# Two-layer trunk: attention mixer, gated delta scan, top-two expert layer

A Trainium2 kernel in Tile, and a series of changes to it. Each change is traced through the code, then its result is given.

The kernel runs a layer with attention, pooling and a feed-forward block, then a layer that projects queries, keys, values and gates, scans them in two directions and ends in a routed expert layer. Products that need precision use a high and a low `F32R` part in `mm3` on the tensor engine; the vector and scalar engines do the elementwise work between PSUM and SBUF, and GPSIMD works on SBUF alone. The scan layer is written as Python generators, which `weave` and `staggered` interleave and `run` drains, so the order of their `next` calls is the order of the code. Tiles come from rotating pools: `w2` with `NW` slots, `u2` with `NU` slots, `psA` and `psB` with four banks each, and `hp` with two slots per tag. Tile derives semaphore waits from the reads and writes of these tiles and frees a slot after its tile's last access.

## The inputs

The reference program's inputs, by name, type and shape:

~~~text
x: float32 [1, 256, 1024]
c: float32 [1, 1024]
ctx: float32 [1, 256, 1024]
c_ctx: float32 [1024]
l0_mod_w: float32 [1024, 6144]
l0_mod_b: float32 [6144]
l0_mix_pre: float32 [1024]
l0_mix_post: float32 [1024]
l0_ffn_pre: float32 [1024]
l0_ffn_post: float32 [1024]
l0_w_in: float32 [1024, 1280]
l0_pool_w: float32 [4, 128, 128]
l0_pool_scale: float32 [512]
l0_sinks: float32 [8]
l0_w_out: float32 [1024, 1024]
l0_ffn_w1: float32 [1024, 2816]
l0_ffn_w3: float32 [1024, 2816]
l0_ffn_w2: float32 [2816, 1024]
l1_mod_w: float32 [1024, 6144]
l1_mod_b: float32 [6144]
l1_mix_pre: float32 [1024]
l1_mix_post: float32 [1024]
l1_ffn_pre: float32 [1024]
l1_ffn_post: float32 [1024]
l1_w_in: float32 [1024, 4128]
l1_conv_w: float32 [5, 3072]
l1_a_log: float32 [2, 8]
l1_dt_bias: float32 [2, 8]
l1_out_norm: float32 [128]
l1_w_out: float32 [1024, 1024]
l1_router: float32 [1024, 8]
l1_moe_w1: float32 [8, 1024, 3584]
l1_moe_w3: float32 [8, 1024, 3584]
l1_moe_w2: float32 [8, 3584, 1024]
~~~

## The kernel

This version passes the check below. Parts that the changes do not touch are left out, as marked.

~~~python
import math
from contextlib import ExitStack
import numpy as np
import concourse.bass as bass
import concourse.tile as tile
from concourse import mybir
from concourse._compat import with_exitstack
F32 = mybir.dt.float32
F32R = mybir.dt.float32r
I32 = mybir.dt.int32
AF = mybir.ActivationFunctionType
OP = mybir.AluOpType
AX = mybir.AxisListType
P = 128
D = 1024
KD = D // P
SEQ = 256
CTX = 256
T = SEQ + CTX
EPS = 1e-6
FFB = 22
NE = 8
FE = 3584
NCH = FE // 512
HD = 128
NH = 8
BIG = 1e30
CAP = 128
NW = 32
NU = 11
LAG = 2
_CONST_COLS = {}
def _constants():
    p = np.arange(P)
    parts = {}
    parts["ident"] = np.eye(P)
    sel = np.zeros((P, 2, P))
    for r in range(2):
        sel[p % 32 == r, r, :] = 1.0
    parts["sel"] = sel.reshape(P, -1)
    parts["tri"] = (p[:, None] <= p[None, :]).astype(float)
    parts["trir"] = (p[:, None] >= p[None, :]).astype(float)
    parts["tris"] = (p[:, None] < p[None, :]).astype(float)
    parts["iota"] = np.broadcast_to(p[None, :], (P, P)).astype(float)
    parts["m16"] = ((p[:, None] % 32) // 16 == np.arange(32)[None, :] // 16).astype(float)
    parts["expand"] = np.repeat((p[:, None] // 16 == np.arange(8)[None, :]).astype(float), 16, 1)
    parts["m64"] = ((p[:, None] // 64 == p[None, :] // 64) & (p[:, None] // 16 != p[None, :] // 16)).astype(float)
    parts["id16"] = (p[:, None] % 16 == np.arange(16)[None, :]).astype(float)
    parts["ew"] = np.broadcast_to(np.arange(NE, 0, -1.0)[None, :], (P, NE))
    cols, at = [], 0
    for name, a in parts.items():
        a = np.ascontiguousarray(a, np.float32).reshape(P, -1)
        _CONST_COLS[name] = (at, a.shape[1])
        at += a.shape[1]
        cols.append(a)
    return np.concatenate(cols, 1)
def _mixer_constants():
    half = 32
    inv = np.float32(10000.0) ** (-np.arange(0, half, 2, dtype=np.float32) / np.float32(half))
    t = np.arange(SEQ)
    pos = [(t // 64).astype(np.float32), (t % 64).astype(np.float32)]
    cos = np.zeros((P, SEQ), np.float32)
    sin = np.zeros((P, SEQ), np.float32)
    for p in range(P):
        d = p % 64
        f = d % 16
        ang = pos[d // 32] * inv[f]
        cos[p] = np.cos(ang)
        sin[p] = np.sin(ang) * (-1.0 if d % 32 < 16 else 1.0)
    mask = np.zeros((P, 2, SEQ), np.float32)
    for qt in range(2):
# ... lines 72 to 81 left out
_CONSTS = _constants()
_MIXC = _mixer_constants()
def _layout(i):
# ... lines 85 to 106 left out
    w = a["l1_w_in"]
    blocks, taps = [], []
    for h0 in range(0, NH, 2):
        for c in (1, 2, 0, 3):
            for h in (h0, h0 + 1):
                at = c * NH * HD + h * HD
                blocks.append(w[:, at:at + HD].reshape(KD, P, HD).transpose(1, 0, 2))
                if c < 3:
                    taps.append(a["l1_conv_w"][:, at:at + HD].T)
    o["w_qkvz"] = np.stack(blocks, 0).reshape(4, 4, 2, P, 1024).transpose(0, 1, 3, 2, 4).reshape(4, 4, P, 2048)
    o["conv"] = np.stack(taps, 1)
    o["w_ab"] = w[:, 4096:].reshape(KD, P, 32).transpose(1, 0, 2).reshape(P, 256)
    o["a_log"] = a["l1_a_log"].reshape(1, 16)
    o["dt_bias"] = a["l1_dt_bias"].reshape(1, 16)
    o["out_norm"] = a["l1_out_norm"].reshape(HD, 1)
    o["router"] = a["l1_router"].reshape(KD, P, NE).transpose(1, 0, 2)
    for n in ("w1", "w3"):
# ... lines 124 to 131 left out
def trunk(ctx, tc, I, out, dbg=None, stop=None):
    nc = tc.nc
    dbg = dbg or {}
    V, S, G, TE = nc.vector, nc.scalar, nc.gpsimd, nc.tensor
    PSUM = bass.MemoryType.PSUM
    cp = ctx.enter_context(tc.tile_pool(name="cp", bufs=1))
    rawp = ctx.enter_context(tc.tile_pool(name="rawp", bufs=3))
    wp = ctx.enter_context(tc.tile_pool(name="wp", bufs=3))
    sp = ctx.enter_context(tc.tile_pool(name="sp", bufs=4))
    pa = ctx.enter_context(tc.tile_pool(name="pa", bufs=4, space=PSUM))
    pb = ctx.enter_context(tc.tile_pool(name="pb", bufs=4, space=PSUM))
    def psA():
        return pa.tile([P, 512], F32, tag="A", name="psA")
    def psB():
        return pb.tile([P, 512], F32, tag="B", name="psB")
    def f(ap):
        return ap.bitcast(F32)
    def dump(name, ap):
        if name in dbg:
            nc.sync.dma_start(dbg[name], ap)
    S.preload_act_table_set("natural_log_exp_and_others")
    cst = cp.tile([P, _CONSTS.shape[1]], F32, name="cst")
    cT = cp.tile([P, KD, 2], F32, name="cT")
    nc.sync.dma_start(cT, I["cT"])
    def C(name):
        at, n = _CONST_COLS[name]
        return cst[:, at:at + n]
    ident = C("ident")
    sel = C("sel").rearrange("p (r m) -> p r m", r=2)
    eps = cp.tile([P, 1], F32, name="eps")
    V.memset(eps, EPS)
    pre = {}
    for l in ("l0", "l1"):
        pre_ = cp.tile([P, 2, KD], F32, name=f"pre_{l}")
# ... lines 166 to 168 left out
    for l in ("l0", "l1"):
        colm_ = cp.tile([P, 6, KD, 2], F32, name=f"colm_{l}")
        colm[l] = colm_
    def load(src, pool=None):
        t = (pool or rawp).tile([P, 2048], F32, tag="raw", name="raw")
        nc.sync.dma_start(t, src)
        return t
    def split_w(src, n=1024):
        hi = wp.tile([P, n], F32R, tag="whi", name="whi")
        lo = wp.tile([P, n], F32R, tag="wlo", name="wlo")
        S.activation(hi, src, AF.Copy)
        V.tensor_sub(lo, src, f(hi))
        return hi, lo
    def mm3(ps, ah, al, bh, bl, start, stop):
        TE.matmul(ps, ah, bh, start=start, stop=False)
        TE.matmul(ps, ah, bl, start=False, stop=False)
        TE.matmul(ps, al, bh, start=False, stop=stop)
    cs = cp.tile([P, KD, 32], F32, name="cs")
    V.memset(cs, 0.0)
    ce = cp.tile([P, KD, 2], F32, name="ce")
    S.activation(ce, cT, AF.Exp, scale=-1.0)
    V.tensor_scalar(ce, ce, 1.0, None, op0=OP.add)
    V.reciprocal(ce, ce)
    V.tensor_mul(cs[:, :, 0:2], ce, cT)
    AB = {}
    rows = {}
    def rstd_of(ss, n, scale):
        r = sp.tile([P, n], F32, tag=f"rstd{n}", name="rstd")
        S.activation(r, ss, AF.Ln, bias=eps, scale=scale)
        S.activation(r, r, AF.Exp, scale=-0.5)
        return r
    def prenorm_row(x_, w2):
        ss = sp.tile([P, 2], F32, tag="ss2", name="ss2")
# ... lines 202 to 206 left out
        st = sp.tile([P, 1], F32, tag="ss", name="ss")
# ... lines 208 to 212 left out
    def to_hT(xns, streams, ab, hh, hl, w2, c0=0, keep=None):
        A, B = ab
# ... lines 215 to 225 left out
    def post_residual(x_, halves, grow, w2):
        ss = sp.tile([P, 2], F32, tag="ss2", name="ss2")
# ... lines 228 to 232 left out
        st = sp.tile([P, 1], F32, tag="ss", name="ss")
# ... lines 234 to 241 left out
    for t in range(2):
        x_ = cp.tile([P, D], F32, name=f"x{t}")
        xt.append(x_)
    hp = ctx.enter_context(tc.tile_pool(name="hp", bufs=2))
    bts = []
    for i in range(2):
        bt_ = cp.tile([P, 512], F32, name=f"bt{i}")
        G.memset(bt_, 0.0)
        bts.append(bt_)
    glast = cp.tile([P, D], F32, name="glast")
    def hT_tiles(n=T):
        hi, lo = [], []
        for i in range(2):
            a_ = hp.tile([P, KD // 2, n], F32R, tag="hh", name="hh")
            b_ = hp.tile([P, KD // 2, n], F32R, tag="hl", name="hl")
            hi.append(a_)
            lo.append(b_)
        return ([hi[k // 4][:, k % 4, :] for k in range(KD)], [lo[k // 4][:, k % 4, :] for k in range(KD)])
    wk = ExitStack()
    wkp = wk.enter_context(tc.tile_pool(name="wkp", bufs=NW))
    gq = wk.enter_context(tc.tile_pool(name="gq", bufs=2))
    l0 = ExitStack()
    xc = l0.enter_context(tc.tile_pool(name="xc", bufs=1))
    for t in range(2, 4):
        x_ = xc.tile([P, D], F32, name=f"x{t}")
# ... lines 267 to 272 left out
    def w2():
        return wkp.tile([P, 512], F32, tag="w2", name="w2")
    def mod_chunk(l, j):
# ... lines 276 to 297 left out
        else:
# ... lines 299 to 303 left out
            if half == 1 and vec in (1, 4):
                A = cp.tile([P, KD, 2], F32, name=f"A_{l}{vec}")
# ... lines 306 to 309 left out
    with ExitStack() as mx:
        mp = mx.enter_context(tc.tile_pool(name="mp", bufs=1))
        mixc = mp.tile([P, _MIXC.shape[1]], F32, name="mixc")
# ... lines 313 to 317 left out
        poolw = mp.tile([P, 4, P], F32, name="poolw")
        nc.gpsimd.dma_start(poolw, I["pool_w"])
        pools = mp.tile([P, 4], F32, name="pools")
        nc.gpsimd.dma_start(pools, I["pool_s"])
        sinkb = mp.tile([P, 8], F32, name="sinkb")
        nc.gpsimd.dma_start(sinkb, I["sinks"].to_broadcast([P, 8]))
        nsink = mp.tile([P, 8], F32, name="nsink")
# ... lines 325 to 332 left out
        def rope(ps):
            dst = w2()
            sh = mp.tile([P, SEQ], F32, tag="sh", name="sh", bufs=2)
            V.stream_shuffle(sh, ps[:, 0:SEQ], shuf)
            V.tensor_mul(sh, sh, sin)
            V.tensor_mul(dst[:, 0:SEQ], ps[:, 0:SEQ], cos)
            V.tensor_add(dst[:, 0:SEQ], dst[:, 0:SEQ], sh)
            S.activation(dst[:, SEQ:T], ps[:, SEQ:T], AF.Copy)
            return dst
        def pool_mix(g, ps):
            u = mp.tile([P, 2, 272], F32, tag="u", name="u", bufs=1)
# ... lines 344 to 348 left out
            for s in range(g + 1):
                nx = mp.tile([P, 2, 272], F32, tag="us", name="us", bufs=2)
# ... lines 351 to 363 left out
            ed = mp.tile([P, 2, 2, 8], F32, tag="ed", name="ed", bufs=1)
# ... lines 365 to 398 left out
        def pool_out(g):
            ps = psA()
            TE.matmul(ps, poolw[:, g, :], dT[g], start=True, stop=True)
            S.activation(ch[g][:, :], ps, AF.Copy, scale=pools[:, g:g + 1])
            V.scalar_tensor_tensor(cl[g][:, :], ps, pools[:, g:g + 1], f(ch[g][:, :]),
                                   op0=OP.mult, op1=OP.subtract)
        def attend(qt, kv):
# ... lines 406 to 411 left out
            nm = sp.tile([P, 4], F32, tag="nm", name="nm")
            l4 = sp.tile([P, 4], F32, tag="l4", name="l4")
            mx_ = sp.tile([P, 4, 2], F32, tag="mx", name="mx")
# ... lines 415 to 429 left out
            es = sp.tile([P, 4], F32, tag="es", name="es")
# ... lines 431 to 480 left out
    with ExitStack() as fx:
        fp = fx.enter_context(tc.tile_pool(name="fp", bufs=1))
# ... lines 483 to 489 left out
        for fb in range(FFB):
# ... lines 491 to 499 left out
            sg = fp.tile([P, T], F32, tag="sg", name="sg", bufs=2)
# ... lines 501 to 508 left out
    def ffn_down(half):
# ... lines 510 to 513 left out
        for s in range(FFB // 2):
            raw = load(I["ffn2"][s])
            gh = gq.tile([P, 512], F32R, tag="gh", name="gh")
            gl = gq.tile([P, 512], F32R, tag="gl", name="gl")
# ... lines 518 to 530 left out
    def stream_hT(half, ps_of):
        xns = [prenorm_row(xt[2 * half + t], w2) for t in range(2)]
        A, B = AB["l1", 0]
        hi = hp.tile([P, KD, SEQ], F32R, tag="hh", name="jh")
        lo = hp.tile([P, KD, SEQ], F32R, tag="hl", name="jl")
        for k2 in range(KD // 2):
            ps = ps_of()
            hf = w2()
            for j in range(2):
# ... lines 540 to 543 left out
                c = slice(j * SEQ, (j + 1) * SEQ)
                S.activation(hf[:, c], ps[:, c], AF.Identity, bias=B[:, k, half:half + 1], scale=A[:, k, half:half + 1])
            hs = hi[:, 2 * k2:2 * k2 + 2, :].rearrange("p k t -> p (k t)")
            S.activation(hs, hf, AF.Copy)
            V.tensor_sub(lo[:, 2 * k2:2 * k2 + 2, :].rearrange("p k t -> p (k t)"), hf, f(hs))
        return hi, lo
# ... lines 550 to 555 left out
    down = ffn_down(0)
    def weave(main, steps, *others):
        done = [0] * len(others)
        for i, _ in enumerate(main):
            for j, (g_, n) in enumerate(others):
                while done[j] * steps < n * (i + 1):
                    done[j] += 1
                    next(g_, None)
                    yield
            yield
    def run(*gens):
        for g_ in gens:
            for _ in g_:
                pass
    l1 = ExitStack()
    lp = l1.enter_context(tc.tile_pool(name="lp", bufs=1))
    up = l1.enter_context(tc.tile_pool(name="up", bufs=NU))
    def u2():
        return up.tile([P, 512], F32, tag="u2", name="u2")
    convw = lp.tile([P, 24, 5], F32, name="convw")
    nc.gpsimd.dma_start(convw, I["conv"])
    alog = lp.tile([P, 2, 1, NH], F32, name="alog")
    nc.gpsimd.dma_start(alog.rearrange("p d t h -> p (d t h)"), I["a_log"].to_broadcast([P, 16]))
    dtb = lp.tile([P, 2, NH], F32, name="dtb")
    nc.gpsimd.dma_start(dtb.rearrange("p d h -> p (d h)"), I["dt_bias"].to_broadcast([P, 16]))
    onorm = lp.tile([P, 1], F32, name="onorm")
    nc.gpsimd.dma_start(onorm, I["out_norm"])
    V.tensor_scalar(onorm, onorm, 0.5, None, op0=OP.mult)
    mhalf = lp.tile([P, 16], F32, name="mhalf")
    V.memset(mhalf, -0.5)
    ones = lp.tile([P, P], F32, name="ones")
    V.memset(ones, 1.0)
    S.activation(alog, alog, AF.Exp)
    raw = rawp.tile([P, 2048], F32, tag="raw", name="raw")
    nc.sync.dma_start(raw[:, :256], I["w_ab"])
    abh = lp.tile([P, 256], F32R, name="abh")
    abl = lp.tile([P, 256], F32R, name="abl")
    S.activation(abh, raw[:, :256], AF.Copy)
    V.tensor_sub(abl, raw[:, :256], f(abh))
    m64 = C("m64")
# ... lines 596 to 598 left out
    def col(i):
        return slice(i * P, (i + 1) * P)
    def decays(half):
# ... lines 602 to 606 left out
        abT = w2()
        S.activation(abT[0:32, 0:SEQ], ps[0:32, 0:SEQ], AF.Copy)
        ps = psB()
        for t in range(2):
            TE.transpose(ps[:, t * 32:(t + 1) * 32], abT[0:32, col(t)], ident[0:32, 0:32])
        ab_ps = ps[:, 0:64].rearrange("p (t d c h) -> p d c t h", t=2, d=2, c=2)
        def small(name):
            return lp.tile([P, 2, 2, NH], F32, name=f"{name}{half}")
        ab2 = lp.tile([P, 2, 2, 2, NH], F32, tag="ab2", name="ab2")
# ... lines 616 to 618 left out
        sgn = lp.tile([P, 2, 2, 2, NH], F32, tag="sgn", name="sgn")
        fl5 = lambda ap: ap.rearrange("p d c t h -> p (d c t h)")
        V.scalar_tensor_tensor(fl5(sgn), fl5(ab2), -1.0, fl5(ab2), op0=OP.mult, op1=OP.max)
        S.activation(sgn, sgn, AF.Exp, scale=-1.0)
        S.activation(sgn, sgn, AF.Ln, bias=1.0)
        gg = lp.tile([P, 2, 2, NH], F32, tag="gg", name="gg")
        lnb = lp.tile([P, 2, 2, NH], F32, tag="lnb", name="lnb")
        for d in range(2):
            V.scalar_tensor_tensor(gg[:, d], ab2[:, d, 0], 0.0, sgn[:, d, 0], op0=OP.max, op1=OP.add)
            V.scalar_tensor_tensor(lnb[:, d], ab2[:, d, 1], 0.0, sgn[:, d, 1], op0=OP.min, op1=OP.subtract)
            V.scalar_tensor_tensor(gg[:, d], gg[:, d], -1.0, alog[:, d].to_broadcast([P, 2, NH]),
# ... lines 630 to 637 left out
        tot = lp.tile([P, 2, 2, NH], F32, tag="tot", name="tot")
# ... lines 639 to 646 left out
        return g
    def blocks(p_, c, half, ps_of):
        jh, jl = hid[half]
        raw = load(I["w_qkvz"][p_, c])
        ps = ps_of()
        for h in range(2):
            wh, wl = split_w(raw[:, h * 1024:(h + 1) * 1024])
            for k in range(KD):
                s = slice(k * P, (k + 1) * P)
                mm3(ps[:, h * SEQ:(h + 1) * SEQ], wh[:, s], wl[:, s], jh[:, k, :], jl[:, k, :], k == 0, k == KD - 1)
            yield ps
    def conv_rows(p_, c, half, ps_of):
        for ps in blocks(p_, c, half, ps_of):
            yield
        o = u2()
        for h in range(2):
            s = slice(h * SEQ, (h + 1) * SEQ)
            blk = 6 * p_ + 2 * c + h
            S.activation(o[:, s], ps[:, s], AF.Copy, scale=convw[:, blk, 2:3])
            for j in (0, 1, 3, 4):
                sh = j - 2
                a, b = h * SEQ + max(0, -sh), (h + 1) * SEQ - max(0, sh)
                V.scalar_tensor_tensor(o[:, a:b], ps[:, a + sh:b + sh], convw[:, blk, j:j + 1], o[:, a:b],
                                       op0=OP.mult, op1=OP.add)
            yield
        th = u2()
        S.activation(th, o, AF.Tanh, scale=0.5)
        V.scalar_tensor_tensor(o, th, 1.0, o, op0=OP.add, op1=OP.mult)
        ps = ps_of()
        for i in range(4):
            TE.transpose(ps[:, col(i)], o[:, col(i)], ident)
        yield ps
    def unit_rows(ps, dst, scale):
        ss = sp.tile([P, 4], F32, tag="ss4", name="ss4")
        sq = u2()
        S.activation(sq, ps, AF.Square)
        V.tensor_reduce(ss, sq.rearrange("p (t c) -> p t c", t=4), axis=AX.X, op=OP.add)
        V.tensor_scalar(ss, ss, 4.0 * EPS, scale, op0=OP.add, op1=OP.mult)
        G.tensor_tensor(ss, ss, mhalf[:, 0:4], op=OP.pow)
        V.tensor_tensor(dst.rearrange("p (t c) -> p t c", t=4), ps.rearrange("p (t c) -> p t c", t=4),
                        ss[:, :, None].to_broadcast([P, 4, HD]), op=OP.mult)
    def turned(src, ps_of):
        ps = ps_of()
        for i in range(4):
            TE.transpose(ps[:, col(i)], src[:, col(i)], ident)
        dst = w2()
        S.activation(dst, ps, AF.Copy)
        return dst
    def staggered(gens, lag):
        active, tick, at = [], 0, 0
        while active or at < len(gens):
            if at < len(gens) and tick >= at * lag:
                active.append(gens[at])
                at += 1
            for g_ in list(active):
                if next(g_, active) is active:
                    active.remove(g_)
                else:
                    yield
            tick += 1
    def project(us, half, ps_of):
        def keys(u):
            for ps in conv_rows(u.p, 0, half, ps_of):
                yield
            u.kr = w2()
            unit_rows(ps, u.kr, 1.0)
            yield
            u.kT = turned(u.kr, ps_of)
            yield
        def values(u):
            for ps in conv_rows(u.p, 1, half, ps_of):
                yield
            u.vr = w2()
            S.activation(u.vr, ps, AF.Copy, scale=0.5)
            yield
        def queries(u):
            for ps in conv_rows(u.p, 2, half, ps_of):
                yield
            q_ = u2()
            unit_rows(ps, q_, float(HD))
            yield
            u.qT = turned(q_, ps_of)
            yield
        def gate(u):
            for ps in blocks(u.p, 3, half, ps_of):
                yield
            th = u2()
            S.activation(th, ps, AF.Tanh, scale=0.5)
            u.gate = w2()
            V.scalar_tensor_tensor(u.gate, th, 1.0, ps, op0=OP.add, op1=OP.mult)
            yield
        todo = [keys(u) for u in us] + [values(u) for u in us]
        if half == 0:
            todo += [queries(u) for u in us] + [gate(u) for u in us]
        return staggered(todo, LAG)
    def mm_heads(lhsT, rhs):
        ps = psB()
        for i in range(4):
            TE.matmul(ps[:, col(i)], lhsT(i), rhs(i), start=True, stop=True)
        return ps
    def ht(h, t):
        return col(2 * h + t)
    dh = lambda ap: ap.rearrange("p (d s) -> p d s", d=2)
    def scores(u):
# ... lines 751 to 753 left out
        for t in range(2):
# ... lines 755 to 759 left out
            for i in range(4):
                d, h = i // 2, i % 2
                S.activation(e[:, col(i)], ps[:, col(i)], AF.Relu, bias=g.nlb[:, d, t, h0 + h:h0 + h + 1], scale=-1.0)
            S.activation(e, e, AF.Exp, scale=-1.0)
            def masked(dst, op):
                for d in range(2):
                    sg = 1 - 2 * d
                    s = slice(256 * d, 256 * d + 256)
                    G.affine_select(dst[:, s].rearrange("p (h i) -> p h i", h=2),
                                    e[:, s].rearrange("p (h i) -> p h i", h=2), pattern=[[0, 2], [sg, P]],
                                    compare_op=op, fill=0.0, base=0, channel_multiplier=-sg)
            if u.half == 0:
                qk = w2()
                masked(qk, OP.is_ge)
                u.QK.append(qk)
            masked(e, OP.is_gt)
            u.P.append(e)
            yield
            kk = psB()
# ... lines 779 to 782 left out
    def read_scores(u):
        for t in range(2):
            kk = psB()
            for h in range(2):
                TE.matmul(kk[:, col(h)], u.kT[:, ht(h, t)], u.qT[:, ht(h, t)], start=True, stop=True)
            V.tensor_mul(dh(u.QK[t]), dh(u.QK[t]), kk[:, None, 0:256].to_broadcast([P, 2, 256]))
            yield
    rev16 = [16 * (i // 16) + 15 - i % 16 for i in range(32)]
    def eliminate(us):
        n = 4 * len(us)
        N = 2 * n
        Pc = w2()[:, :N * 32].rearrange("p (n d h c) -> p n d h c", d=2, h=2, c=32)
        Pcf = Pc.rearrange("p n d h c -> p (n d h) c")
        for j, u in enumerate(us):
            for t in range(2):
                for q in range(4):
# ... lines 799 to 802 left out
        X = w2()
        Y = w2()
# ... lines 805 to 819 left out
        V.stream_shuffle(half(Y, 1)[:, :, 0], half(Y, 0)[:, :, 0], rev16)
        for j, u in enumerate(us):
            u.Y = [(sh(Y, 1)[:, 2 * j + t, 0], sh(Y, 0)[:, 2 * j + t, 1]) for t in range(2)]
    def inverse(u, t):
        Pt = u.P[t].rearrange("p (s i) -> p s i", s=4)
        Ye = u2()
        for d in range(2):
            src = u.Y[t][d]
            src = (src[:, :, ::-1] if d == 0 else src)[:, :, None, :].to_broadcast([P, 2, 8, 16])
            G.tensor_tensor(Ye[:, d * 256:d * 256 + 256].rearrange("p (s b c) -> p s b c", s=2, b=8), src,
                            expand[:, None, :, :].to_broadcast([P, 2, 8, 16]), op=OP.mult)
# ... lines 831 to 836 left out
        X = u2()
        S.activation(X, ps, AF.Copy)
        yield
        ps = mm_heads(lambda i: Po[:, col(i)], lambda i: X[:, col(i)])
        Gs = X
        S.activation(Gs, ps, AF.Copy)
        H = Ye
        for it in range(3):
            yield
            ps = mm_heads(lambda i: Gs[:, col(i)], lambda i: H[:, col(i)])
            H = Po if it % 2 == 0 else u2()
# ... lines 848 to 854 left out
        X2 = Gs
        S.activation(s4(X2)[a, 0:2, 0:64], s4(ps)[a, 0:2, 0:64], AF.Copy)
        S.activation(s4(X2)[b, 2:4, 64:128], s4(ps)[b, 2:4, 64:128], AF.Copy)
        yield
        ps = psB()
        for i in range(4):
            r, o = (a, b) if i < 2 else (b, a)
            TE.matmul(ps[o, i * P:i * P + 64], Pt[r, i, o], s4(X2)[r, i, r], start=True, stop=True)
        G2 = Ye
        S.activation(s4(G2)[b, 0:2, 0:64], s4(ps)[b, 0:2, 0:64], AF.Copy, scale=-1.0)
        S.activation(s4(G2)[a, 2:4, 0:64], s4(ps)[a, 2:4, 0:64], AF.Copy, scale=-1.0)
        yield
        ps = psB()
        for i in range(4):
            r, o = (a, b) if i < 2 else (b, a)
            TE.matmul(ps[r, i * P:i * P + 64], G2[o, i * P:i * P + 64], s4(H)[o, i, o], start=True, stop=True)
        V.tensor_copy(s4(H)[a, 0:2, b], s4(ps)[a, 0:2, 0:64])
        V.tensor_copy(s4(H)[b, 2:4, a], s4(ps)[b, 2:4, 0:64])
        u.T[t] = H
        yield
    state = {}
    def scan(u):
        g = decay[u.half]
        h0 = 2 * u.p
        lat = u.half == 0
        st = state.get(u.p)
        Ti = u.T
        if lat:
            u.o = w2()
        for step in range(2):
            tt = (step, 1 - step)
            tile_ = lambda i: (i % 2, tt[i // 2])
            if st is None:
                rv = lambda i: u.vr[:, ht(*tile_(i))]
            else:
                ps = mm_heads(lambda i: u.kT[:, ht(*tile_(i))], lambda i: st[:, col(i)])
                r = u2()
                for i in range(4):
                    h, t = tile_(i)
                    V.scalar_tensor_tensor(r[:, col(i)], ps[:, col(i)], g.neg_eg[:, i // 2, t, h0 + h:h0 + h + 1],
                                           u.vr[:, ht(h, t)], op0=OP.mult, op1=OP.add)
                rv = lambda i: r[:, col(i)]
                yield
            ps = mm_heads(lambda i: Ti[tile_(i)[1]][:, col(i)], rv)
            last = lat and step == 1
            if not last:
                vs = u2()
                for d in range(2):
                    s = slice(256 * d, 256 * d + 256)
                    V.tensor_tensor(vs[:, s].rearrange("p (h c) -> p h c", h=2), ps[:, s].rearrange("p (h c) -> p h c", h=2),
                                    g.bed[:, d, tt[d], h0:h0 + 2, None].to_broadcast([P, 2, HD]), op=OP.mult)
            yield
            if lat:
                y = u2()
                S.activation(y, ps, AF.Copy)
                ps4 = mm_heads(lambda i: u.qT[:, ht(*tile_(i))], lambda i: st[:, col(i)])
                yield
                ps5 = mm_heads(lambda i: u.QK[tt[i // 2]][:, col(i)], lambda i: y[:, col(i)])
                for d in range(2):
                    ot = u.o[:, 256 * tt[d]:256 * tt[d] + 256]
                    src = ps5[:, 256 * d:256 * d + 256]
                    if step == 0:
                        S.activation(ot, src, AF.Copy)
                    else:
                        V.tensor_add(ot, ot, src)
                    for h in range(2):
                        V.scalar_tensor_tensor(ot[:, col(h)], ps4[:, col(2 * d + h)], g.eg[:, d, tt[d], h0 + h:h0 + h + 1],
                                               ot[:, col(h)], op0=OP.mult, op1=OP.add)
            if not last:
                ps3 = mm_heads(lambda i: u.kr[:, ht(*tile_(i))], lambda i: vs[:, col(i)])
                sn = w2()
                if st is None:
                    S.activation(sn, ps3, AF.Copy)
                else:
                    for i in range(4):
                        h, t = tile_(i)
                        V.scalar_tensor_tensor(sn[:, col(i)], st[:, col(i)], g.cd[:, i // 2, t, h0 + h:h0 + h + 1],
                                               ps3[:, col(i)], op0=OP.mult, op1=OP.add)
                st = sn
            yield
        state[u.p] = st
    yhl = []
    def gated(u):
        ss = sp.tile([P, 4], F32, tag="ss4", name="ss4")
        sq = u2()
        S.activation(sq, u.o, AF.Square)
        V.tensor_reduce(ss, sq.rearrange("p (t c) -> p t c", t=4), axis=AX.X, op=OP.add)
        V.tensor_scalar(ss, ss, 1.0 / HD, EPS, op0=OP.mult, op1=OP.add)
        G.tensor_tensor(ss, ss, mhalf[:, 0:4], op=OP.pow)
        if not yhl:
            yhl.append(hp.tile([P, KD, SEQ], F32R, tag="hh", name="yh"))
            yhl.append(hp.tile([P, KD, SEQ], F32R, tag="hl", name="yl"))
        yh, yl = yhl
        yield
        on = u2()
        ps = psB()
        for t in range(2):
            for h in range(2):
                i = 2 * t + h
                S.activation(on[:, col(i)], u.o[:, col(i)], AF.Copy, scale=ss[:, i:i + 1])
                TE.transpose(ps[:, ht(h, t)], on[:, col(i)], ident)
        y = u2()
        V.scalar_tensor_tensor(y, ps, onorm, u.gate, op0=OP.mult, op1=OP.mult)
        hs = yh[:, 2 * u.p:2 * u.p + 2, :].rearrange("p k t -> p (k t)")
        S.activation(hs, y, AF.Copy)
        V.tensor_sub(yl[:, 2 * u.p:2 * u.p + 2, :].rearrange("p k t -> p (k t)"), y, f(hs))
        yield
    def chain(us):
        for u in us:
            yield from scores(u)
        yield from eliminate(us)
        a, b = us
        def inv(u):
            u.T = {}
            for _ in zip(inverse(u, 0), inverse(u, 1)):
                yield
        def rest(u):
            if u.half == 0:
                yield from read_scores(u)
            yield from scan(u)
            if u.half == 0:
                yield from gated(u)
        yield from inv(a)
        r = rest(a)
        yield from weave(inv(b), 9, (r, 9))
        yield from r
        yield from rest(b)
    def quad(i, half):
        us = []
        for p_ in (2 * i, 2 * i + 1):
            u = Ctx()
            u.p, u.half = p_, half
            us.append(u)
        return us
    def prepare():
        yield from down
        hid[0] = stream_hT(0, psA)
        yield
        decay[0] = decays(0)
        yield
    def gates():
        for m in (4, 5, 10, 11):
            mod_chunk("l1", m)
            yield
    decay = {1: decays(1)}
    q0, q1 = quad(0, 1), quad(1, 1)
    run(weave(project(q0, 1, psB), 20, (down, 2)))
    run(weave(chain(q0), 40, (project(q1, 1, psB), 26), (down, 4)))
    prep = prepare()
    run(weave(chain(q1), 30, (prep, 8)), prep)
    for t in range(4):
        dump(f"xb{t}", xt[t])
    l0, l1_ = quad(0, 0), quad(1, 0)
    run(project(l0, 0, psA))
    second = project(l1_, 0, psA)
    run(weave(chain(l0), 50, (second, 60)), second)
    gt = gates()
    run(weave(chain(l1_), 50, (gt, 4)), gt)
    acc = {}
    for t in range(2):
# ... lines 1015 to 1033 left out
    mo = ctx.enter_context(tc.tile_pool(name="mo", bufs=1))
    rw2 = ctx.enter_context(tc.tile_pool(name="rw2", bufs=2))
    tm = ctx.enter_context(tc.tile_pool(name="tm", bufs=4))
    def m2():
        return tm.tile([P, 512], F32, tag="m2", name="m2")
    router = mo.tile([P, KD, NE], F32, name="router")
    nc.gpsimd.dma_start(router, I["router"])
    A1, B1 = AB["l1", 1]
    xnh = mo.tile([P, 2, D], F32R, name="xnh")
    xnl = mo.tile([P, 2, D], F32R, name="xnl")
    xns = []
    for t in range(2):
        xn = prenorm_row(xt[t], m2)
        xns.append(xn)
        for i in range(2):
            s = slice(i * 512, (i + 1) * 512)
            S.activation(xnh[:, t, s], xn[i], AF.Copy)
            V.tensor_sub(xnl[:, t, s], xn[i], f(xnh[:, t, s]))
    lg_ps = psB()
    for k in range(KD):
# ... lines 1054 to 1056 left out
        hf = mo.tile([P, SEQ], F32, tag="hf", name="hf", bufs=2)
        S.activation(hf, ps[:, :SEQ], AF.Identity, bias=B1[:, k, 0:1], scale=A1[:, k, 0:1])
        TE.matmul(lg_ps[0:NE, :SEQ], router[:, k, :], hf, start=k == 0, stop=k == KD - 1)
    lgT = mo.tile([NE, SEQ], F32, name="lgT")
# ... lines 1061 to 1064 left out
    lg = mo.tile([P, 2, NE], F32, name="lg")
# ... lines 1066 to 1069 left out
    for r in range(2):
        v_ = mo.tile([P, 2], F32, name=f"v{r}")
        V.tensor_reduce(v_, cur, axis=AX.X, op=OP.max)
        eq = mo.tile([P, 2, NE], F32, name=f"eq{r}")
        V.tensor_tensor(eq, cur, v_[:, :, None].to_broadcast([P, 2, NE]), op=OP.is_equal)
        V.tensor_mul(eq, eq, ewb)
        w_ = mo.tile([P, 2], F32, name=f"w{r}")
        V.tensor_reduce(w_, eq, axis=AX.X, op=OP.max)
        V.tensor_tensor(eq, eq, w_[:, :, None].to_broadcast([P, 2, NE]), op=OP.is_equal)
        ohs.append(eq)
        vals.append(v_)
        if r == 0:
            nx = mo.tile([P, 2, NE], F32, name="lg2")
            keep = mo.tile([P, 2, NE], F32, name="keep")
            V.tensor_scalar(keep, eq, -1.0, 1.0, op0=OP.mult, op1=OP.add)
            V.tensor_mul(nx, lg, keep)
            V.scalar_tensor_tensor(nx, eq, -3e38, nx, op0=OP.mult, op1=OP.add)
            cur = nx
    e2 = mo.tile([P, 2], F32, name="e2")
    V.tensor_sub(e2, vals[1], vals[0])
    S.activation(e2, e2, AF.Exp)
    g1 = mo.tile([P, 2], F32, name="g1")
    V.tensor_scalar(g1, e2, 1.0, None, op0=OP.add)
    V.reciprocal(g1, g1)
    V.tensor_mul(e2, e2, g1)
    comb = mo.tile([P, 2, NE], F32, name="comb")
    picked = mo.tile([P, 2, NE], F32, name="picked")
# ... lines 1097 to 1100 left out
    ones8 = mo.tile([P, P], F32, name="ones8")
# ... lines 1102 to 1108 left out
    pos = mo.tile([P, 2, NE], F32, name="pos")
    V.scalar_tensor_tensor(pos, picked, -4096.0, ps[:, 0:2 * NE].rearrange("p (t e) -> p t e", t=2),
                           op0=OP.mult, op1=OP.add)
    V.tensor_scalar(pos, pos, 4096.0, None, op0=OP.add)
    most = mo.tile([P, 1], F32, name="most")
    V.tensor_reduce(most, ps[:, 2 * NE:3 * NE], axis=AX.X, op=OP.max)
    most_i = mo.tile([P, 1], I32, name="most_i")
# ... lines 1116 to 1119 left out
    for t in range(2):
        y_ = mo.tile([P, D], F32, name=f"yacc{t}")
        G.memset(y_, 0.0)
        yacc.append(y_)
    iota = C("iota")
    def route(cols, base):
        n = len(cols)
        oh = mo.tile([P, 2, 2, P], F32R, tag="oh", name="oh", bufs=2)
        width = P if base else CAP
        if n < 2 or width < P:
            V.tensor_scalar(oh.rearrange("p t e s -> p (t e s)"), cst[:, 0:4 * P], 0.0, None, op0=OP.mult)
        for i, c in enumerate(cols):
            for t in range(2):
                V.tensor_scalar(oh[:, t, i, :width], iota[:, :width], float(base), c(pos, t), op0=OP.add, op1=OP.is_equal)
        xh = hp.tile([P, KD, 2, P], F32R, tag="hh", name="xh")
        xl = hp.tile([P, KD, 2, P], F32R, tag="hl", name="xl")
        for k in range(KD):
# ... lines 1137 to 1141 left out
            hf = mo.tile([P, SEQ], F32, tag="hf", name="hf", bufs=2)
# ... lines 1143 to 1150 left out
        oT = mo.tile([P, 2, 2, P], F32R, tag="oT", name="oT", bufs=2)
# ... lines 1152 to 1154 left out
    def slab(src):
        turn[0] += 1
        return load(src, rw2 if turn[0] % 3 == 0 else rawp)
    def expert(w, i, routed, gain):
        xh, xl, oT = routed
        y = [psB(), psB()]
        for c in range(NCH):
# ... lines 1162 to 1178 left out
            gh = mo.tile([P, 512], F32R, tag="gh", name="gh", bufs=2)
            gl = mo.tile([P, 512], F32R, tag="gl", name="gl", bufs=2)
# ... lines 1181 to 1191 left out
        yh_ = mo.tile([P, D], F32R, tag="yh", name="yh_", bufs=1)
        yl_ = mo.tile([P, D], F32R, tag="yl", name="yl_", bufs=1)
# ... lines 1194 to 1204 left out
    def column(e):
        return lambda a, t: a[:, t, e:e + 1]
# ... lines 1207 to 1212 left out
    with tc.If(n_most > CAP):
        with tc.For_i(0, NE) as e:
            one = mo.tile([P, 2, 2], F32, name="one")
# ... lines 1216 to 1223 left out
def kernel(**inputs):
# ... lines 1225 to 1230 left out
    aps = {n: nc.dram_tensor("in_" + n, a.shape, mybir.dt.from_np(a.dtype), kind="ExternalInput").ap()
           for n, a in arrays.items()}
    out = nc.dram_tensor("out", (1, SEQ, D), F32, kind="ExternalOutput").ap()
# ... lines 1234 to 1238 left out
~~~

## The check

Each version is built for the chip and then run in the instruction-level simulator with its race detector on. The run must end, and the outputs must be finite and agree with the reference within bounds. A version can fail by a data race (a PSUM bank conflict among them), a semaphore race, a deadlock, NaN or inf, wrong values, a read of memory that it has not written, or a refusal by the build. The simulator fills memory that was never written with NaN and refuses most reads of bytes that still belong to an earlier tile. Tile gives a tile its slot at its first write; tiles of one tag take their slots in the order in which the code first writes them, while other ready work may be reordered; a deadlock over slots is found when the kernel is built.

## Change 1, to the kernel above

~~~diff
--- before.py
+++ after.py
@@ -28,7 +28,6 @@
 CAP = 128
 NW = 32
 NU = 11
-LAG = 2
 _CONST_COLS = {}
 def _constants():
     p = np.arange(P)
@@ -692,20 +691,8 @@
         dst = w2()
         S.activation(dst, ps, AF.Copy)
         return dst
-    def staggered(gens, lag):
-        active, tick, at = [], 0, 0
-        while active or at < len(gens):
-            if at < len(gens) and tick >= at * lag:
-                active.append(gens[at])
-                at += 1
-            for g_ in list(active):
-                if next(g_, active) is active:
-                    active.remove(g_)
-                else:
-                    yield
-            tick += 1
     def project(us, half, ps_of):
-        def keys(u):
+        for u in us:
             for ps in conv_rows(u.p, 0, half, ps_of):
                 yield
             u.kr = w2()
@@ -713,32 +700,29 @@
             yield
             u.kT = turned(u.kr, ps_of)
             yield
-        def values(u):
+        for u in us:
             for ps in conv_rows(u.p, 1, half, ps_of):
                 yield
             u.vr = w2()
             S.activation(u.vr, ps, AF.Copy, scale=0.5)
             yield
-        def queries(u):
-            for ps in conv_rows(u.p, 2, half, ps_of):
+            if half == 0:
+                for ps in conv_rows(u.p, 2, half, ps_of):
+                    yield
+                q_ = u2()
+                unit_rows(ps, q_, float(HD))
                 yield
-            q_ = u2()
-            unit_rows(ps, q_, float(HD))
-            yield
-            u.qT = turned(q_, ps_of)
-            yield
-        def gate(u):
-            for ps in blocks(u.p, 3, half, ps_of):
+                u.qT = turned(q_, ps_of)
                 yield
-            th = u2()
-            S.activation(th, ps, AF.Tanh, scale=0.5)
-            u.gate = w2()
-            V.scalar_tensor_tensor(u.gate, th, 1.0, ps, op0=OP.add, op1=OP.mult)
-            yield
-        todo = [keys(u) for u in us] + [values(u) for u in us]
         if half == 0:
-            todo += [queries(u) for u in us] + [gate(u) for u in us]
-        return staggered(todo, LAG)
+            for u in us:
+                for ps in blocks(u.p, 3, half, ps_of):
+                    yield
+                th = u2()
+                S.activation(th, ps, AF.Tanh, scale=0.5)
+                u.gate = w2()
+                V.scalar_tensor_tensor(u.gate, th, 1.0, ps, op0=OP.add, op1=OP.mult)
+                yield
     def mm_heads(lhsT, rhs):
         ps = psB()
         for i in range(4):
@@ -975,9 +959,7 @@
             if u.half == 0:
                 yield from gated(u)
         yield from inv(a)
-        r = rest(a)
-        yield from weave(inv(b), 9, (r, 9))
-        yield from r
+        yield from weave(inv(b), 10, (rest(a), 10))
         yield from rest(b)
     def quad(i, half):
         us = []
~~~

The change replaces the staggered generators in `project` with serial loops over the units, and in `chain` it weaves `rest(a)` with `inv(b)` at a ratio of 10 to 10 without the later `yield from r`. Two things are to be checked: whether the `u2` and `psB` slots are freed in the new first-write order, and whether `rest(a)` reaches its end inside `weave` for both halves.

`o = u2()` is written in the conv loop, lives over that loop's two yields and is last read by the transposes. With `th` beside it, serial `project` has at most two `u2` tiles live. Each of two zipped inverses prints three `u2()` tiles (`Ye`, `X`, one in the loop), and `scan` keeps `vs` and `y`: ten of `NU = 11`. Of the four `psB` banks `project` keeps one over a yield. The staggered form kept no fewer, so both pools hold.

At 10 to 10, `weave` calls `next` on `rest(a)` once per step of `inv(b)`. In half 1 `scan` yields five times and the sixth call stores `state[u.p]`; `inverse` prints seven yields, enough. In half 0 `read_scores` yields twice, `scan` eight times and `gated` twice, so `hs` is written on the twelfth call. Seven printed yields fall short, and so do the ten steps that the call reckons with.

Units 0 and 2 therefore never write their part of `yh`, and blocks 0, 1, 4 and 5 stay unwritten. Its "hh" slot belonged to `jh`; reading `yh` for the layer's output meets `jh`'s bytes.

Verdict: it reads memory that it has not written, or goes out of bounds.

Result: the version read memory that it had not written, or went out of bounds.

~~~text
RuntimeError: Attempt to read data for sbuf tensor yh_8268 (id: 1085) accessed memory that's potentially conflicting with
  - jh_4078 (line 533, id: 610)
~~~

## Change 2, to the kernel above

This one passes the check and is taken as given; a later change starts from it.

~~~diff
--- before.py
+++ after.py
@@ -28,7 +28,6 @@
 CAP = 128
 NW = 32
 NU = 11
-LAG = 2
 _CONST_COLS = {}
 def _constants():
     p = np.arange(P)
@@ -692,20 +691,8 @@
         dst = w2()
         S.activation(dst, ps, AF.Copy)
         return dst
-    def staggered(gens, lag):
-        active, tick, at = [], 0, 0
-        while active or at < len(gens):
-            if at < len(gens) and tick >= at * lag:
-                active.append(gens[at])
-                at += 1
-            for g_ in list(active):
-                if next(g_, active) is active:
-                    active.remove(g_)
-                else:
-                    yield
-            tick += 1
     def project(us, half, ps_of):
-        def keys(u):
+        for u in us:
             for ps in conv_rows(u.p, 0, half, ps_of):
                 yield
             u.kr = w2()
@@ -713,32 +700,29 @@
             yield
             u.kT = turned(u.kr, ps_of)
             yield
-        def values(u):
+        for u in us:
             for ps in conv_rows(u.p, 1, half, ps_of):
                 yield
             u.vr = w2()
             S.activation(u.vr, ps, AF.Copy, scale=0.5)
             yield
-        def queries(u):
-            for ps in conv_rows(u.p, 2, half, ps_of):
+            if half == 0:
+                for ps in conv_rows(u.p, 2, half, ps_of):
+                    yield
+                q_ = u2()
+                unit_rows(ps, q_, float(HD))
                 yield
-            q_ = u2()
-            unit_rows(ps, q_, float(HD))
-            yield
-            u.qT = turned(q_, ps_of)
-            yield
-        def gate(u):
-            for ps in blocks(u.p, 3, half, ps_of):
+                u.qT = turned(q_, ps_of)
                 yield
-            th = u2()
-            S.activation(th, ps, AF.Tanh, scale=0.5)
-            u.gate = w2()
-            V.scalar_tensor_tensor(u.gate, th, 1.0, ps, op0=OP.add, op1=OP.mult)
-            yield
-        todo = [keys(u) for u in us] + [values(u) for u in us]
         if half == 0:
-            todo += [queries(u) for u in us] + [gate(u) for u in us]
-        return staggered(todo, LAG)
+            for u in us:
+                for ps in blocks(u.p, 3, half, ps_of):
+                    yield
+                th = u2()
+                S.activation(th, ps, AF.Tanh, scale=0.5)
+                u.gate = w2()
+                V.scalar_tensor_tensor(u.gate, th, 1.0, ps, op0=OP.add, op1=OP.mult)
+                yield
     def mm_heads(lhsT, rhs):
         ps = psB()
         for i in range(4):
~~~

## Change 3, on top of change 2

~~~diff
--- before.py
+++ after.py
@@ -864,7 +864,7 @@
         st = state.get(u.p)
         Ti = u.T
         if lat:
-            u.o = w2()
+            u.o = [w2() for _ in range(2)]
         for step in range(2):
             tt = (step, 1 - step)
             tile_ = lambda i: (i % 2, tt[i // 2])
@@ -895,7 +895,7 @@
                 yield
                 ps5 = mm_heads(lambda i: u.QK[tt[i // 2]][:, col(i)], lambda i: y[:, col(i)])
                 for d in range(2):
-                    ot = u.o[:, 256 * tt[d]:256 * tt[d] + 256]
+                    ot = u.o[tt[d]][:, 0:256]
                     src = ps5[:, 256 * d:256 * d + 256]
                     if step == 0:
                         S.activation(ot, src, AF.Copy)
@@ -921,7 +921,8 @@
     def gated(u):
         ss = sp.tile([P, 4], F32, tag="ss4", name="ss4")
         sq = u2()
-        S.activation(sq, u.o, AF.Square)
+        for t in range(2):
+            S.activation(sq[:, t * 256:t * 256 + 256], u.o[t][:, 0:256], AF.Square)
         V.tensor_reduce(ss, sq.rearrange("p (t c) -> p t c", t=4), axis=AX.X, op=OP.add)
         V.tensor_scalar(ss, ss, 1.0 / HD, EPS, op0=OP.mult, op1=OP.add)
         G.tensor_tensor(ss, ss, mhalf[:, 0:4], op=OP.pow)
@@ -935,7 +936,7 @@
         for t in range(2):
             for h in range(2):
                 i = 2 * t + h
-                S.activation(on[:, col(i)], u.o[:, col(i)], AF.Copy, scale=ss[:, i:i + 1])
+                S.activation(on[:, col(i)], u.o[t][:, col(h)], AF.Copy, scale=ss[:, i:i + 1])
                 TE.transpose(ps[:, ht(h, t)], on[:, col(i)], ident)
         y = u2()
         V.scalar_tensor_tensor(y, ps, onorm, u.gate, op0=OP.mult, op1=OP.mult)
@@ -959,9 +960,7 @@
             if u.half == 0:
                 yield from gated(u)
         yield from inv(a)
-        r = rest(a)
-        yield from weave(inv(b), 9, (r, 9))
-        yield from r
+        yield from weave(inv(b), 10, (rest(a), 10))
         yield from rest(b)
     def quad(i, half):
         us = []
~~~

The change keeps `u.o` as two `w2` tiles, using 256 columns of each, and weaves `rest(a)` with `inv(b)` at 10 to 10 without the later `yield from r`. Two things are to be checked: whether `gated` runs to its end for every unit of half 0, and whether the `NW` slots of `w2` cover all live tiles with the second `u.o` tile.

`gated` writes `hs` after its first `yield`. In half 0 `read_scores` yields twice and `scan` four times per step, eight in all, so `gated` starts on the eleventh `next` and writes `hs` on the twelfth. At 10 to 10 `weave` makes one call per step of `inv(b)`; `inverse` prints seven yields, and the call itself reckons with ten. Nothing resumes the generator, so `gated` of the first unit of each quad is lost.

`u.o` takes one more `w2` slot, but the lost `gated` leaves that unit's `u.gate` without a reader, and its slot is freed after the write. The first unit's sum equals that of the version it starts from. During `rest(b)` three states, five projections, two `QK`, two `T`, two `u.o`, `sn` and ten tiles of the next quad make at most 25 of 32.

Only units 1 and 3 write `yh`, in blocks 2, 3, 6 and 7. The tile takes an "hh" slot of `hp` that `jh` held, so reading the other blocks for the layer's output touches bytes that are still `jh`'s, and `yl` has the same gap.

Verdict: it reads memory that it has not written, or goes out of bounds.

Result: the version read memory that it had not written, or went out of bounds.

~~~text
RuntimeError: Attempt to read data for sbuf tensor yh_8271 (id: 1087) accessed memory that's potentially conflicting with
  - jh_4078 (line 533, id: 610)
~~~

## Change 4, to the kernel above

~~~diff
--- before.py
+++ after.py
@@ -975,9 +975,7 @@
             if u.half == 0:
                 yield from gated(u)
         yield from inv(a)
-        r = rest(a)
-        yield from weave(inv(b), 9, (r, 9))
-        yield from r
+        yield from weave(inv(b), 10, (rest(a), 10))
         yield from rest(b)
     def quad(i, half):
         us = []
~~~

The change passes `rest(a)` directly to `weave` alongside `inv(b)` with both counts set to 10, and drops the following `yield from r`. Two things are to be checked: whether `chain(q0)` yields often enough for `project(q1, 1, psB)` to finish, and whether the steps of `inv(b)` carry `rest(a)` through `scan` and `gated` to the end in each half.

`staggered` passes on 7 yields per `keys` and 6 per `values`, 26 in half 1, and the 26th `next` comes at the main generator's step 39, where 25·40 < 26·39. Both 9 to 9 and 10 to 10 give `rest(a)` one call per step of `inv(b)`, so `weave` yields equally often. In half 1 `scan` yields twice in step 0 and three times in step 1 and ends on the sixth call, while `inverse` prints seven yields. The dropped `yield from r` therefore added nothing there, and `chain(q0)` keeps the step count of the passing kernel.

In half 0 `rest(a)` is longer: two yields in `read_scores`, eight in `scan`, two in `gated`. The write to `hs` needs the twelfth call. The seven printed yields of `inverse` do not reach it, nor do the ten steps that the call names, and the generator is then abandoned.

The first units, 0 and 2, own blocks 0, 1, 4 and 5 of `yh`. Units 1 and 3 fill the other four. `yh` sits in an "hh" slot last held by `jh`, so the layer's output product tries to read bytes that are still `jh`'s.

Verdict: it reads memory that it has not written, or goes out of bounds.

Result: the version read memory that it had not written, or went out of bounds.

~~~text
RuntimeError: Attempt to read data for sbuf tensor yh_8268 (id: 1085) accessed memory that's potentially conflicting with
  - jh_4078 (line 534, id: 610)
~~~
